# A change to a kernel

A Trainium2 kernel in raw Bass. Each change is traced through the code before it is run; then its result is given, and at the end why.

## The inputs

From the reference program:

~~~python
D_MODEL = 1024
BATCH = 1
SEQ = 512
DEPTH = 1
D_CONV = 1024
CONV_K = 31
D_RNN = 1280
LRU_HEADS = 16
LRU_BLOCK = D_RNN // LRU_HEADS
LRU_CONV_K = 4
LRU_C = 8.0
D_FF = ((int(math.ceil(8 * D_MODEL / 3)) + 255) // 256) * 256
IN_SPLITS = (2 * D_CONV, D_RNN, D_RNN, D_MODEL, D_MODEL)
D_IN = sum(IN_SPLITS)
EPS = 1e-6
D_FF_2 = 2816
N_MOD = 9
GLA_HEADS = 4
GLA_DK = D_MODEL // 2
GLA_DV = D_MODEL
GLA_HK = GLA_DK // GLA_HEADS
GLA_HV = GLA_DV // GLA_HEADS
GLA_RANK = 16
GLA_TAU = 16.0
GLA_CHUNK = 64
FOX_HEADS = 16
FOX_HD = D_MODEL // FOX_HEADS
FOX_W = FOX_HEADS * FOX_HD
Q_BLOCK = 128
SPLITS = (GLA_DK, GLA_DK, GLA_DV, GLA_RANK, GLA_DV, FOX_W, FOX_W, FOX_W, FOX_HEADS, D_MODEL, D_MODEL)
IN_COLS = 2 * GLA_DK + 2 * GLA_DV + GLA_RANK + 3 * FOX_W + FOX_HEADS + 2 * D_MODEL
_drawn_inputs = setup_inputs
def setup_inputs(seed=0):
    out = dict(first_inputs(seed))
    for name, value in second_inputs(seed + 1).items():
        if name != "x":
            out[name + "_2"] = value
    return out
def setup_inputs(seed=0):
    import zlib
    import numpy as np
    out = dict(_drawn_inputs(seed))
    spreads = {}
    factors = {'norm1_g': 4.742,
     'b_in': 2.683,
     'conv_dw_b': 10.443,
     'conv_ln_g': 28.54,
     'conv_ln_b': 29.64,
     'conv_b_out': 20.989,
     'lru_conv_b': 3.307,
     'lru_ba': 29.467,
     'lru_bx': 25.29,
     'norm2_g': 11.569,
     'norm_f_g': 2.668,
     'g_post_2': 3.064,
     'b_a_2': 4.912,
     'b_f_2': 52.408,
     'g_gla_2': 64.879,
     'w_pb_2': 4.3}
    for name, (base, spread) in spreads.items():
        noise = np.random.default_rng([zlib.crc32(name.encode()), seed]).standard_normal(out[name].shape)
        drawn = base * np.exp(spread * noise) if base else spread * noise
        out[name] = __import__('jax').numpy.asarray(drawn.astype(out[name].dtype))
    for name, factor in factors.items():
        out[name] = (out[name] * factor).astype(out[name].dtype)
    return out
~~~

## The kernel

This version passes the check below. Parts that the changes do not touch are left out, as marked.

~~~python
from contextlib import ExitStack
import concourse.bass as bass
from concourse import mybir
F32 = mybir.dt.float32
F32R = mybir.dt.float32r
I32 = mybir.dt.int32
U8 = mybir.dt.uint8
ACT = mybir.ActivationFunctionType
ALU = mybir.AluOpType
AX_X = mybir.AxisListType.X
ds = bass.ds
P = 128
T = 512
D = 1024
KD = D // P
D_RNN = 1280
KR = D_RNN // P
# ... lines 18 to 20 left out
FA, FB = 12, 10
PAD, LPAD = TAPS - 1, LTAPS - 1
EPS = 1e-6
GLA_HEADS, GLA_V = 4, 256
FOX_HEADS, FOX_HD = 16, 64
# ... lines 26 to 31 left out
def make_plan():
# ... lines 33 to 39 left out
    for name, panels, tiles in order:
# ... lines 41 to 44 left out
    p, t, panels, tiles = plan["rv"]
# ... lines 46 to 52 left out
COLS = {}
NCOLS = 0
# ... lines 55 to 59 left out
    COLS[_n] = (NCOLS, _c)
    NCOLS += _c
FILL_A = {n: 8 * i for i, n in enumerate(["h1", "u2", "mix", "hf1", "hf2", "hmix2", "ob", "hf3"])}
FILL_B = {}
# ... lines 64 to 66 left out
    FILL_B[_n] = _b
    _b += _c
NORM = {n: i for i, n in enumerate(["n1", "ln", "n2", "nf", "post1", "pre2", "post2", "pre3", "post3"])}
# ... lines 70 to 79 left out
def build(nc, stream, ada, xT, cols_d, consts_d, masks_d, wa2_d, out, spill_ga, spill_gb, spill_rv):
    ctx = ExitStack()
    with ctx:
# ... lines 83 to 91 left out
        b_hi = sb("b_hi", [P, FA, T], F32R)
        b_lo = sb("b_lo", [P, FA, T], F32R)
        U_ST, X_ST = PAD + T, LPAD + T
        XR0 = (KD + 1) * U_ST
        X0 = XR0 + (KR + 1) * X_ST
        S0 = X0 + KR * T
        G_END = S0 + 9 * T
        G = sb("G", [P, G_END])
        sq = sb("sq", [P, 2, T])
        tmp = sb("tmp", [P, 2, T])
        cols = sb("cols", [P, NCOLS])
        consts = sb("consts", [P, 2, P])
        ones = sb("ones", [P, P])
# ... lines 105 to 109 left out
        lru_c = sb("lru_c", [P, 2, 10])
        lru_t = sb("lru_t", [P, 4, 10])
        ident = consts[:, 0, :]
        tri = consts[:, 1, :]
        def col(name, k):
            at, n = COLS[name]
            return cols[:, at + k:at + k + 1] if isinstance(k, int) else cols[:, ds(k + at, 1)]
        def tiles(at, n):
            return G[:, at:at + n * T].rearrange("p (n t) -> p n t", t=T)
        X = tiles(X0, KD)
        U = G[:, 0:XR0].rearrange("p (n t) -> p n t", t=U_ST)
        XR = G[:, XR0:X0].rearrange("p (n t) -> p n t", t=X_ST)
# ... lines 122 to 128 left out
        Y = tiles(0, KD)
        A5 = [AR[:, 0, :], AR[:, 1, :], G[:, KD * T:(KD + 1) * T], sq[:, 0, :], sq[:, 1, :]]
        ADA = G[:, 0:ADA_SLOTS * D].rearrange("p (n t) -> p n t", t=D)
        ADA_SUM = G[:, KD * T + 2 * D:KD * T + 3 * D]
        SIL = tiles(KD * T + 3 * D, 2)
        QK = tiles(0, 8)
        LA = tiles(8 * T, 4)
        VA = G[:, 12 * T:20 * T].rearrange("p (n t) -> p n t", t=D)
        B0 = X0 + KD * T
        BC, KC, EE, EB, KQ, AD = (G[:, B0 + i * T:B0 + (i + 1) * T] for i in range(6))
# ... lines 139 to 141 left out
        LT = tiles(B0, 5)
        wa2 = G[0:16, B0 + 5 * T:B0 + 6 * T]
        RESET, LOW = sq[:, 0, :], sq[:, 1, :]
        E2 = [KC, EE]
        ONH = G[:, 0:8 * T].rearrange("p (h t e) -> p h t e", h=GLA_HEADS, e=GLA_V)
        R2 = G[:, B0:B0 + 8 * T].rearrange("p (n t) -> p n t", t=D)
        VB = VA
        OB = G[:, 0:8 * T].rearrange("p (n t) -> p n t", t=D)
# ... lines 150 to 156 stand in the diff
        bank = [ctx.enter_context(nc.psum_tensor(f"bank{i}", [P, T], F32)) for i in range(6)]
        pair = ctx.enter_context(nc.psum_tensor("bank6", [P, 2 * T], F32))
        bank += [pair[:, 0:T], pair[:, T:2 * T]]
        ADA_ACC = pair[:, :]
        AUX, BCAST = bank[4], bank[5]
# ... lines 162 to 167 left out
        b_val, b_hi_w, opb = sem("b_val"), sem("b_hi_w"), sem("opb")
        ld_x = [sem(f"ld_x_{i}") for i in range(4)]
        ld_c, ld_m, ld_w2, ld_ga, ld_gb, ld_x2 = (sem(f"ld_{n}") for n in ("c", "m", "w2", "ga", "gb", "x2"))
        vchain = sem("vchain")
        achain = sem("achain")
        const_ready = sem("const_ready")
        sq_ready = sem("sq_ready")
        sq_summed = sem("sq_summed")
        pair_ready = sem("pair_ready")
# ... lines 177 to 190 left out
        lam_e, silc = sem("lam_e"), sem("silc")
# ... lines 192 to 205 left out
        gate2 = sem("gate2")
# ... lines 207 to 211 left out
        class Steps:
            def __init__(self, eng, s):
                self.eng, self.s, self.n, self.i, self.per = eng, s, 0, None, 0
            def next(self, ins):
                self.n += 1
                ins.then_inc(self.s, 1)
                self.eng.wait_ge(self.s, self.n if self.i is None else self.i * self.per + self.n)
# ... lines 219 to 224 left out
            def begin(self, i, per):
                self.i, self.per, self.at = i, per, self.n
            def end(self, turns):
                assert self.n - self.at == self.per, (self.n - self.at, self.per)
                self.n += self.per * (turns - 1)
                self.i = None
        def wait_used(eng, name, i, s):
            eng.wait_ge(used, i * per_turn(name)[0] + (PLAN[name][0] + s + 1 + SRING))
        def wait_evac(eng, name, i, j):
            t = PLAN[name][1] + j
            eng.wait_ge(evac[t % 4], i * per_turn(name)[1] + (t // 4 + 2))
        def bank_of(name, j):
            return bank[(PLAN[name][1] + j) % 4]
        def evac_of(name, j):
            return evac[(PLAN[name][1] + j) % 4]
        block = ctx.enter_context(nc.Block())
        @block.sync
        def _(sp):
            def load(base, i, s):
                p = base + s
                sp.wait_ge(lo_done, i * 8 + (p + 1))
                src = stream[p] if isinstance(i, int) else stream[ds(i * 8 + p, 1)].rearrange("a p c -> p (a c)")
                sp.dma_start(raw[:, p % RING, :], src).then_inc(raw_landed[p % RING], 16)
# ... lines 248 to 273 left out
            for k in range(KD):
                sp.wait_ge(x_ready, X_FINAL + k + 1)
                sp.dma_start(out[:, k, :], X[:, k, :]).then_inc(out_done, 16)
            sp.wait_ge(out_done, 16 * KD)
        @block.gpsimd
        def _(pool):
# ... lines 280 to 291 left out
            def add_pairs(norm):
                for j in range(4):
                    pool.wait_ge(sq_ready, 8 * norm + 2 * j + 2)
                    pool.tensor_tensor(PAIRS[:, j, :], SQ8[:, 2 * j, :], SQ8[:, 2 * j + 1, :], ALU.add)\
                        .then_inc(pair_ready, 1)
            def add_up(norm, k):
                pool.wait_ge(sq_ready, 8 * norm + k + 1)
                if k == 1:
                    pool.tensor_tensor(SQ_ACC, sq[:, 0, :], sq[:, 1, :], ALU.add).then_inc(sq_summed, 2)
                else:
                    pool.wait_ge(sq_summed, 8 * norm + k)
                    pool.tensor_tensor(SQ_ACC, SQ_ACC, sq[:, k % 2, :], ALU.add).then_inc(sq_summed, 1)
            pool.wait_ge(const_ready, 1)
            at = 0
            for norm, stage, K in (("n1", "win", 0), ("n2", "mix", KD), ("post1", "dn2b", FB), ("pre2", "qka", 0),
                                   ("post2", "wout", KD),
                                   ("pre3", "gu3a", 0), ("post3", "dn3b", FB)):
                if K:
                    for k in range(1, KD - 1):
                        to = min(PLAN[stage][0] + ((k + 1) * K - 1) // 4 + 1 + AHEAD, NPANELS)
                        low_run(at, to)
                        add_up(NORM[norm], k)
                        at = to
# ... lines 315 to 321 stand in the diff
                        to = PLAN[stage][0] + 8 * (k + 4)
                        low_run(at, to)
                        at = to
# ... lines 325 to 327 left out
                        pool.tensor_tensor(SQ_ACC, U[:, 0, PAD:U_ST] if k == 1 else SQ_ACC, U[:, k, PAD:U_ST], ALU.add)\
# ... lines 329 to 331 left out
        def _(act):
            own = Steps(act, achain)
            def split(name, i, s):
# ... lines 335 to 340 left out
                act.activation(whi[:, p % SRING, :], raw[:, p % RING, :], ACT.Copy).then_inc(hi_done, 1)
            def tick(name, i, s, n=2):
                for x in range(s, s + n):
                    split(name, i, x + AHEAD)
            def square(norm, k, value):
                if 8 * norm + k - 1 > 0:
                    act.wait_ge(sq_summed, 8 * norm + k - 1)
                act.activation(sq[:, k % 2, :], value, ACT.Square).then_inc(sq_ready, 1)
            def pair_square(k, value):
                act.activation(SQ8[:, k, :], value, ACT.Square).then_inc(sq_ready, 1)
            def round_a(fill, val, shift=None, name=None):
                for k in range(KD):
                    if k in (0, 5, 6, 7):
                        tick(name, 0, max(k - 4, 0), 1)
                    act.wait_ge(a_val, val + k + 1)
                    if shift is None:
                        act.activation(a_hi[:, k, :], tmp[:, k % 2, :], ACT.Copy).then_inc(a_hi_w, 1)
                    else:
                        act.activation(a_hi[:, k, :], tmp[:, k % 2, :], ACT.Identity, bias=shift(k)).then_inc(a_hi_w, 1)
# ... lines 360 to 369 left out
            def gates_turn(name, i, begun=0):
                for pr in range(2):
# ... lines 372 to 374 left out
                    act.activation(SIL[:, pr, :], bank_of(name, 2 * pr)[:, :], ACT.Silu)\
                       .then_inc(evac_of(name, 2 * pr), 1)
                    wide_tick(name, i, 2 * pr + 1)
                    wait_evac(act, name, i, 2 * pr + 1)
                    act.activation(b_hi[:, ds(i * 2 + pr, 1), :].rearrange("p a t -> p (a t)"), tmp[:, pr, :],
                                   ACT.Copy).then_inc(b_hi_w, 1)
            def ffn_down(name, K, norm, copy):
                for m in range(KD):
                    packed_tick(name, m, K)
                    if copy:
                        wait_used(act, name, 0, ((m + 1) * K - 1) // 4)
                        act.activation(Y[:, m, :], bank_of(name, m)[:, :], ACT.Copy).then_inc(evac_of(name, m), 1)
# ... lines 387 to 389 left out
            def ffn(n, norm):
# ... lines 391 to 393 left out
                ffn_down(f"dn{n}b", FB, norm, False)
            for j in range(4):
                act.dma_start(X[:, 2 * j:2 * j + 2, :], xT[:, 2 * j:2 * j + 2, :]).then_inc(ld_x[j], 16)
            act.dma_start(consts[:, :, :], consts_d).then_inc(ld_c, 16)
            act.dma_start(cols[:, :], cols_d).then_inc(ld_c, 16)
            act.dma_start(G[:, 0:8 * P], masks_d.rearrange("p a b -> p (a b)")).then_inc(ld_m, 16)
            act.wait_ge(const_ready, 1)
            for k in range(KD):
                if k % 2 == 0:
                    act.wait_ge(ld_x[k // 2], 16)
                pair_square(k, X[:, k, :])
            act.wait_ge(ld_c, 32)
            own.next(act.activation(lru_t[:, 0, :], cols[:, COLS["lru_lambda"][0]:COLS["lru_lambda"][0] + KR], ACT.Abs))
            act.activation(lru_t[:, 1, :], lru_t[:, 0, :], ACT.Exp, scale=-1.0).then_inc(lam_e, 1)
            act.activation(small[:, 7, 0:8], cols[:, COLS["c_2"][0]:COLS["c_2"][0] + 8], ACT.Silu).then_inc(silc, 1)
            for s in range(AHEAD):
                split("win", 0, s)
            round_a("h1", 0, name="win")
# ... lines 412 to 453 left out
            def lru_gates(half, some=range(5)):
                name = f"gates{half}"
                for m in some:
                    if half:
                        act.wait_ge(lru_done, m + 1)
                    for w in range(2):
# ... lines 460 to 465 left out
                        act.activation(R5[:, m, :] if w == 0 else IG[:, n % 2, :], bank_of(name, o)[:, :], ACT.Sigmoid,
                                       bias=col("lru_bx" if w else "lru_ba", n)).then_inc(evac_of(name, o), 1)
            def lru_decay(half):
                for m in range(5):
                    n = 5 * half + m
                    wait_evac(act, f"gates{half}", 0, 2 * m)
                    act.activation(A5[m], R5[:, m, :], ACT.Exp, scale=lru_c[:, 0, n:n + 1]).then_inc(achain, 1)
                    own.n += 1
                    act.wait_ge(achain, own.n)
                    act.activation(R5[:, m, :], R5[:, m, :], ACT.Tanh, scale=lru_c[:, 1, n:n + 1]).then_inc(decay, 1)
# ... lines 476 to 529 left out
            def softplus_step(func, scale, bias):
                for h in range(5):
                    rows = slice(0, P) if h < 4 else slice(32, 48)
                    src = LT[rows, h, :] if func != ACT.Abs else (LA[rows, h, :] if h < 4 else LOW[rows, :])
# ... lines 534 to 614 left out
            def keep_qk(i, j):
                act.activation(QF[:, j % 4, :], bank_of("qkb", j)[:, :], ACT.Copy,
                               scale=FOX_HD ** -0.5 if j % 2 == 0 else 1.0).then_inc(evac_of("qkb", j), 1)
# ... lines 618 to 625 left out
            for m in range(KD):
                act.wait_ge(b_val, m + 1)
                act.activation(b_hi[:, m, :], tmp[:, m % 2, :], ACT.Copy).then_inc(b_hi_w, 1)
            def fox_turn(i, next_qk):
                for u in range(17):
                    if u < 16:
                        n = (u % 4 + 1) * P
                        act.wait_ge(fox_m, i * 16 + (u + 1))
                        act.wait_ge(fox_t, i * 16 + (u + 1))
                        act.activation(PR[:, u % 2, 0:n], bank[6 + u % 2][:, 0:n], ACT.Exp,
                                       bias=small[:, 6, u % 4:u % 4 + 1], accum_out=small[:, 5, u % 4:u % 4 + 1])\
                           .then_inc(fox_p, 1)
                    if u:
                        w = u - 1
                        n = (w % 4 + 1) * P
                        act.wait_ge(fox_t, i * 16 + (w + 3))
                        act.wait_ge(fox_o, i * 16 + (w + 1))
# ... lines 643 to 648 stand in the diff
                    for j in (6, 7):
                        wait_used(act, "qkb", i, 2 * j + 1)
                        keep_qk(i, j)
            with act.Fori(0, FOX_HEADS // 4 - 1) as i:
                fox_turn(i, True)
# ... lines 654 to 674 stand in the diff
                act.activation(Y[:, m, :], bank_of("wout", m)[:, :], ACT.Copy).then_inc(evac_of("wout", m), 1)
                wait_evac(act, "wout", 0, m)
                square(NORM["post2"], m, Y[:, m, :])
            for k in range(KD):
                act.wait_ge(x_ready, 2 * KD + k + 1)
                pair_square(k, X[:, k, :])
            round_a("hf3", 48, lambda k: mods[:, 48 + k:49 + k], "gu3a")
            ffn(3, NORM["post3"])
        @block.tensor
        def _(pe):
            def panel(name, i, s, ks, out_ps, ops, first, last, q0=0, done=True, ready=None):
                p = PLAN[name][0] + s
                pe.wait_ge(lo_done, i * per_turn(name)[0] + (p + 1 + RING))
                hi, lo = ops
                for q, k in enumerate(ks):
                    if ready:
                        pe.wait_ge(ready[0], ready[1] + k + 1)
                    c = slice((q0 + q) * P, (q0 + q + 1) * P)
                    w_hi, w_lo = whi[:, p % SRING, c], wlo[:, p % SRING, c]
                    pe.matmul(out_ps, w_hi, hi[:, k, :], start=first and q == 0, stop=False)
                    pe.matmul(out_ps, w_lo, hi[:, k, :], start=False, stop=False)
                    mm = pe.matmul(out_ps, w_hi, lo[:, k, :], start=False, stop=last and q == len(ks) - 1)
                if done:
                    mm.then_inc(used, 1)
            def bank_free(name, i, j):
                t = PLAN[name][1] + j
                pe.wait_ge(evac[t % 4], i * per_turn(name)[1] + (t // 4 + 1))
            OPA, OPB = (a_hi, a_lo), (b_hi, b_lo)
# ... lines 703 to 708 left out
            def stage8(name, ops, ready, fill, turns):
                with pe.Fori(0, turns) as i:
                    for j in range(4):
                        tile8(name, i, j, ops, ready, fill, j == 0)
# ... lines 713 to 748 left out
            def sum_tile(k, value, done):
                for tt in range(4):
                    mm = pe.matmul(AUX[:, tt:tt + 1], value[:, tt * P:(tt + 1) * P], ones[:, 0:1],
                                   start=(k == 0 and tt == 0), stop=(k == KD - 1 and tt == 3), skip_group_check=True)
                if done is not None:
                    mm.then_inc(done, 1)
            def sum_up(norm):
                pe.wait_ge(sq_summed, 8 * norm + KD - 1)
                sum_tile(0, SQ_ACC, None)
                sum_square(norm, KD - 1)
            def sum_square(norm, k):
                pe.wait_ge(sq_ready, 8 * norm + k + 1)
                sum_tile(k, sq[:, k % 2, :], sq_summed)
            def sum_pairs(n, norm):
                for j in range(4):
                    pe.wait_ge(pair_ready, 4 * n + j + 1)
                    for tt in range(4):
                        mm = pe.matmul(AUX[:, tt:tt + 1], PAIRS[:, j, tt * P:(tt + 1) * P], ones[:, 0:1],
                                       start=(j == 0 and tt == 0), stop=(j == 3 and tt == 3), skip_group_check=True)
                    mm.then_inc(sq_summed, 2)
            def sum_both(k):
                pe.wait_ge(sq_ready, 8 * NORM["nf"] + k + 1)
                for tt in range(4):
# ... lines 772 to 778 stand in the diff
                for half, K in (("a", FA), ("b", FB)):
                    name = f"gu{n}{half}"
                    turns = K // 2
                    with_ada = 0 if not ada_mods else (6 if half == "a" else 3)
                    if with_ada:
                        m0 = 0 if half == "a" else 6
                        def ada_sum(turns_done):
                            pe.wait_ge(ada_used, turns_done * 8 + (8 * m0 + ADA_SLOTS))
                            for j in range(8):
                                mm = pe.matmul(AUX[:, 8 + j:9 + j], ADA_SUM[:, j * P:(j + 1) * P], ones[:, 0:1],
                                               start=(j == 0), stop=(j == 7), skip_group_check=True)
                            mm.then_inc(ada_psum, 1)
# ... lines 791 to 804 left out
                    for m in range(KD):
                        tile_packed(name, m, K, OPB, opb, FILL_B[f"ffn{n}{half}"])
                        if n == 1 and half == "b" and m:
                            sum_both(m - 1)
                if n == 1:
                    sum_both(KD - 1)
# ... lines 811 to 818 stand in the diff
            def sum_two(s):
                for k in (2 * s, 2 * s + 1):
                    if k < KD:
                        sum_square(NORM["ln"], k)
                if s == 5:
                    broadcast(3)
# ... lines 825 to 834 left out
            def lru_gates(half):
                name = f"gates{half}"
                for o in range(10):
# ... lines 838 to 840 left out
                    pe.wait_ge(opb, FILL_B["xb"] + 5 * half + ks[-1] + 1)
# ... lines 842 to 848 left out
                tile8("convo1", 0, m, OPA, opa, FILL_A["u2"], False)
            for m in range(KD):
                tile_packed("lruo", m, KR, OPB, opb, FILL_B["yb"])
# ... lines 852 to 865 stand in the diff
                pe.wait_ge(lo_done, i * per_turn(name)[0] + (p + 1 + RING))
                for j in range(4):
                    if k == 0:
                        bank_free(name, i, j)
                    c = slice(j * P, (j + 1) * P)
                    out_ps = bank_of(name, j)[:, :]
# ... lines 872 to 874 left out
                    mm = pe.matmul(out_ps, lo[:, k, c], w_hi, start=False, stop=k == KD - 1)
                mm.then_inc(used, 1)
# ... lines 877 to 889 left out
            with pe.Fori(0, GLA_HEADS) as i:
                def wait_in(what):
                    pe.wait_ge(gla_in, i * len(GLA_IN) + (GLA_IN.index(what) + 2))
# ... lines 893 to 898 left out
                def wait_cp(what):
                    pe.wait_ge(gla_cp, i * len(GLA_CP) + (GLA_CP.index(what) + 2))
                def wait_exp(what):
                    pe.wait_ge(gla_exp, i * len(GLA_EXP) + (GLA_EXP.index(what) + 2))
# ... lines 903 to 905 left out
                for c in range(4):
                    cc = slice(c * P, (c + 1) * P)
                    mm = pe.matmul(bank[6][:, cc], KC[:, cc], q_h[:, cc], start=True, stop=True)
                mm.then_inc(gla_mm, 1)
                for l in range(1, 8):
# ... lines 911 to 913 left out
                    for c in range(4):
                        cc = slice(c * P, (c + 1) * P)
                        mm = pe.matmul(bank[6 + l % 2][:, cc], KQ[:, cc], KQ[:, cc], start=True, stop=True)
                    mm.then_inc(gla_mm, 1)
# ... lines 918 to 920 left out
                pe.matmul(bank[6][:, 0:3 * P], KQ[:, 0:P], QX[:, 0:3 * P], start=True, stop=True).then_inc(gla_mm, 1)
# ... lines 922 to 928 left out
                for t in range(4):
                    out_ps = bank[4 + t // 2][:, t % 2 * GLA_V:(t % 2 + 1) * GLA_V]
                    for j in range(t + 1):
                        a = AD[:, t * P:(t + 1) * P] if j == t else AO[:, place[j, t] * P:(place[j, t] + 1) * P]
                        mm = pe.matmul(out_ps, a, VA[:, j, ds(i * GLA_V, GLA_V)], start=j == 0, stop=j == t)
                    if t % 2:
                        mm.then_inc(gla_mm, 1)
# ... lines 936 to 938 left out
            for m in range(KD):
                if m >= 2:
                    pe.wait_ge(b_val, m - 1)
                for t in range(4):
                    mm = pe.transpose(bank[6 + m % 2][:, t * P:(t + 1) * P],
# ... lines 944 to 949 stand in the diff
                    n = (t + 1) * P
                    r = slice(FOX_HD * (h % 2), FOX_HD * (h % 2 + 1))
                    s_ps = bank[6 + u % 2][:, 0:n]
                    pe.wait_ge(fox_p, i * 16 + (u + 1))
                    if t == 0:
                        pe.wait_ge(fox_nf, i * 4 + (h + 1))
                        wait_evac(pe, "qkb", i, h // 2 * 2)
                        wait_evac(pe, "qkb", i, h // 2 * 2 + 1)
                    pe.matmul(s_ps, QF[r, 2 * (h // 2), t * P:(t + 1) * P], QF[r, 2 * (h // 2) + 1, 0:n],
                              start=True, stop=False)
                    pe.matmul(s_ps, ONES_R[32:64, :], NFH[32:64, h % 2, 0:n], start=False, stop=True)\
                      .then_inc(fox_s, 1)
                scores(0)
                scores(1)
                for u in range(16):
                    h, t = u // 4, u % 4
                    pe.wait_ge(fox_p, i * 16 + (u + 3))
                    pe.wait_ge(fox_out, i * 16 + (u + 1))
                    for j in range(t + 1):
                        c = slice(j * P, (j + 1) * P)
                        mm = pe.transpose(bank[4 + u % 2][:, c], PR[:, u % 2, c], ident)
                    mm.then_inc(fox_t, 1)
                    if u < 14:
                        scores(u + 2)
                    if next_qk:
                        j = 4 + u // 4
                        if u % 4 == 0:
                            bank_free("qkb", i, j)
# ... lines 978 to 983 stand in the diff
                                       VB[:, j, ds(i * (4 * FOX_HD) + h * FOX_HD, FOX_HD)],
                                       start=j == 0, stop=j == t)
                    mm.then_inc(fox_o, 1)
            with pe.Fori(0, FOX_HEADS // 4 - 1) as i:
                fox_turn(i, True)
            fox_turn(FOX_HEADS // 4 - 1, False)
            pe.wait_ge(fox_out, 64 + 2)
# ... lines 991 to 1009 stand in the diff
        def _(dve):
            own = Steps(dve, vchain)
            stat = [0]
            filled = {"a": 0, "b": 0}
            def settle():
                for s, n in ((opa, filled["a"]), (opb, filled["b"])):
# ... lines 1016 to 1033 left out
            def norm_stat(norm):
                dve.wait_ge(sq_summed, 8 * (norm + 1))
                rsqrt(AUX[:, 0:4], 4, 1.0 / D)
                diagonal(small[:, 1, :])
                dve.wait_ge(bc_ready, stat[0])
# ... lines 1039 to 1046 left out
            def operand_a(fill, scale, shift=None):
                for k in range(KD + 1):
                    if k < KD:
                        if k > 1:
                            dve.wait_ge(opa, FILL_A[fill] + k - 1)
                        dve.scalar_tensor_tensor(out=tmp[:, k % 2, :], in0=X[:, k, :], scalar=scale(k), in1=BCAST[:, :],
                                                 op0=ALU.mult, op1=ALU.mult).then_inc(a_val, 1)
                    if k:
                        lo_a(fill, k - 1, shift)
                filled["a"] = FILL_A[fill] + KD
# ... lines 1057 to 1067 left out
            def gate_pair(name, i, pr, at):
                wait_evac(dve, name, i, 2 * pr)
                wait_used(dve, name, i, 5 + 2 * pr)
                dve.wait_ge(opb, i * 2 + (at + pr - 1))
                dve.tensor_tensor(tmp[:, pr, :], SIL[:, pr, :], bank_of(name, 2 * pr + 1)[:, :], ALU.mult)\
                   .then_inc(evac_of(name, 2 * pr + 1), 1)
                dve.wait_ge(b_hi_w, i * 2 + (at + pr + 1))
                dve.tensor_tensor(b_lo[:, ds(i * 2 + pr, 1), :].rearrange("p a t -> p (a t)"), tmp[:, pr, :],
                                  b_hi[:, ds(i * 2 + pr, 1), :].rearrange("p a t -> p (a t)").bitcast(F32),
                                  ALU.subtract).then_inc(opb, 1)
# ... lines 1078 to 1087 left out
            def ffn(n, with_ada):
                for half, K in (("a", FA), ("b", FB)):
# ... lines 1090 to 1122 left out
                    for m in range(KD):
                        if n > 1 and half == "a":
                            break
                        acc = X if n == 1 else Y
# ... lines 1127 to 1129 left out
                        dve.tensor_tensor(acc[:, m, :], acc[:, m, :], bank_of(name, m)[:, :], ALU.add)\
                           .then_inc(evac_of(name, m), 1)
            dve.memset(ones[:, :], 1.0).then_inc(vchain, 1)
# ... lines 1133 to 1138 left out
                dve.memset(small[:, 4, 0:1], 0.0).then_inc(s, 1)
                dve.wait_ge(s, 1)
            dve.memset(small[:, 5, 0:1], 0.0).then_inc(const_ready, 1)
# ... lines 1142 to 1149 stand in the diff
            dve.wait_ge(ld_m, 16)
# ... lines 1151 to 1173 stand in the diff
                for k in range(lo, hi):
                    src = U[:, ds(m + 1, 1), k:k + T].rearrange("p a t -> p (a t)")
                    wk = cols[:, ds(m + (COLS["conv_dw_w"][0] + 8 * k), 1)]
                    acc = odd if k % 2 else even
                    if k == 0:
                        ins = dve.tensor_scalar(acc, src, wk, cols[:, ds(m + COLS["conv_dw_b"][0], 1)],
                                                ALU.mult, ALU.add)
                    elif k == 1:
# ... lines 1182 to 1186 left out
                    if k == TAPS - 1:
                        own.all()
                        dve.tensor_tensor(dst, even, tmp[:, 0, :], ALU.add).then_inc(conv_done, 1)
                        dve.wait_ge(conv_done, m + 1)
            with dve.Fori(0, 2) as i:
                own.begin(i, TAPS)
                for pr in range(4):
                    j = pr % 2
                    dve.wait_ge(evac[2 * j + 1], i * 2 + (pr // 2 + 2))
                    dve.scalar_tensor_tensor(
                        out=U[:, ds(i * 4 + (pr + 1), 1), PAD:U_ST].rearrange("p a t -> p (a t)"), in0=bank[2 * j][:, :],
                        scalar=cols[:, ds(i * 8 + (COLS["b_in"][0] + 2 * pr), 1)], in1=R5[:, j, :],
                        op0=ALU.add, op1=ALU.mult).then_inc(evac[2 * j], 1)
# ... lines 1200 to 1205 stand in the diff
                own.end(KD - 2)
            def lru_conv(m):
                wait_evac(dve, "win", 0, 16 + m)
                dst, acc = XR[:, m, LPAD:X_ST], bank[6 + m % 2][:, :]
                for k in range(LTAPS):
                    src = XR[:, m + 1, k:k + T]
                    if k == 0:
                        ins = dve.tensor_scalar(acc, src, col("lru_conv_w", m), col("lru_conv_b", m), ALU.mult, ALU.add)
# ... lines 1214 to 1218 left out
                dve.tensor_copy(b_hi[:, m, :], dst).then_inc(b_hi_w, 1)
                dve.wait_ge(b_hi_w, m + 1)
                dve.tensor_tensor(b_lo[:, m, :], dst, b_hi[:, m, :].bitcast(F32), ALU.subtract).then_inc(opb, 1)
# ... lines 1222 to 1229 left out
            for k in range(KD):
                dve.tensor_tensor(U[:, k, PAD:U_ST], U[:, k, PAD:U_ST], BCAST[:, :], ALU.subtract).then_inc(centred, 1)
# ... lines 1232 to 1240 left out
            def lru_variance(half):
                for m in range(5):
# ... lines 1243 to 1246 left out
                    dve.scalar_tensor_tensor(out=R5[:, m, :], in0=tmp[:, 0, :], scalar=1.0, in1=R5[:, m, :],
                                             op0=ALU.add, op1=ALU.mult).then_inc(var_ready, 1)
            def lru_scan(half, m):
# ... lines 1250 to 1255 left out
                dve.tensor_tensor(RG[:, n, :], tmp[:, 1, :], RG[:, n, :], ALU.mult).then_inc(lru_done, 1)
                dve.wait_ge(lru_done, n + 1)
                dve.tensor_copy(b_hi[:, n, :], RG[:, n, :]).then_inc(b_hi_w, 1)
                dve.wait_ge(b_hi_w, KR + n + 1)
                dve.tensor_tensor(b_lo[:, n, :], RG[:, n, :], b_hi[:, n, :].bitcast(F32), ALU.subtract)\
                   .then_inc(opb, 1)
            def conv_out(half, m):
# ... lines 1263 to 1266 left out
                dve.scalar_tensor_tensor(out=g, in0=bank_of(f"convo{half}", m)[:, :], scalar=col("conv_b_out", 4 * half + m),
                                         in1=g, op0=ALU.add, op1=ALU.mult).then_inc(evac_of(f"convo{half}", m), 1)
            norm_stat(NORM["ln"])
            for k in range(KD + 1):
                if k < KD:
                    if k > 1:
                        dve.wait_ge(opa, FILL_A["u2"] + k - 1)
                    dve.scalar_tensor_tensor(out=tmp[:, k % 2, :], in0=U[:, k, PAD:U_ST], scalar=col("conv_ln_g", k),
                                             in1=BCAST[:, :], op0=ALU.mult, op1=ALU.mult).then_inc(a_val, 1)
# ... lines 1276 to 1458 left out
            for m in range(KD + 1):
                if m < KD:
                    dve.wait_ge(oa_t, m + 1)
                    if m >= 2:
                        dve.wait_ge(opb, FILL_B["oa"] + m - 1)
                    dve.tensor_scalar(tmp[:, m % 2, :], bank[6 + m % 2][:, :], col("g_gla_2", m), None, ALU.mult)\
                       .then_inc(b_val, 1)
                if m:
# ... lines 1467 to 1474 stand in the diff
                    dve.tensor_scalar(NFH[32:64, h % 2, :], FHL[32:64, :].bitcast(F32),
                                      small[32:64, 7, ds(i * 4 + h, 1)], None, ALU.mult).then_inc(fox_nf, 1)
                def maximum(u):
                    t = u % 4
                    s_ps = bank[6 + u % 2]
                    dve.wait_ge(fox_s, i * 16 + (u + 1))
                    own.next(dve.tensor_tensor(s_ps[:, t * P:(t + 1) * P], s_ps[:, t * P:(t + 1) * P], tri, ALU.add))
# ... lines 1482 to 1488 stand in the diff
                for u in range(16):
                    h, t = u // 4, u % 4
# ... lines 1491 to 1494 left out
                    dve.wait_ge(fox_o, i * 16 + (u + 3))
                    own.next(dve.reciprocal(small[:, 1, u % 2:u % 2 + 1], small[:, 5, t:t + 1]))
# ... lines 1497 to 1521 stand in the diff
                    dve.tensor_tensor(b_lo[:, m - 1, :], tmp[:, (m - 1) % 2, :], b_hi[:, m - 1, :].bitcast(F32),
                                      ALU.subtract).then_inc(opb, 1)
            filled["a"], filled["b"] = FILL_A["ob"] + KD, FILL_B["merged"] + KD
            norm_stat(NORM["post2"])
            residual(1)
            norm_stat(NORM["pre3"])
# ... lines 1528 to 1565 left out
def kernel(**inputs):
# ... lines 1567 to 1582 left out
    w2 = v["w_in_2"][0]
# ... lines 1584 to 1610 left out
    cols = np.concatenate(columns, 1)
# ... lines 1612 to 1625 left out
    args.append(nc.dram_tensor("spill_rv", (P, 4 * KD, T), F32, kind="Internal").ap())
# ... lines 1627 to 1630 left out
~~~

## The check

Each version is built for the chip and then run in the instruction-level simulator with its race detector on. The run must end, and the outputs must be finite and agree with the reference within bounds. A version can fail by a data race, a semaphore race, a deadlock, NaN or inf, wrong values, a read of memory that it has not written, or a refusal by the build. The simulator fills memory that was never written with NaN and refuses most reads of bytes that still belong to an earlier tile.

## Change 1, to the kernel above

~~~diff
--- before.py
+++ after.py
@@ -150,7 +150,11 @@
         QF = tiles(8 * T, 4)
         PR, PT = tiles(B0, 2), tiles(B0 + 2 * T, 2)
         FHL, FLO, NFH, ONES_R = b_lo[:, 9, :], b_lo[32:48, 10, :], b_hi[:, 8:10, :], b_lo[:, 8, 0:P]
-        GA2, GB2 = tiles(12 * T, KD), tiles(B0, KD)
+        GA2, PA7 = tiles(12 * T, KD), tiles(B0 + 4 * T, 7)
+        def gb2(m):
+            return QF[:, m, :] if m < 4 else tiles(B0, 4)[:, m - 4, :]
+        def pa_out(m):
+            return PA7[:, m, :] if m < 7 else sq[:, 0, :]
         assert B0 + 11 * T <= G_END and 20 * T <= X0
         SQ8, PAIRS = tiles(8 * T, KD), tiles(16 * T, 4)
         SQ_ACC = tmp[:, 1, :]
@@ -315,7 +319,8 @@
                 else:
                     to = PLAN[stage][0] + (AHEAD if at else 0)
                     low_run(at, to)
-                    add_pairs(NORM[norm])
+                    if norm != "n1":
+                        add_pairs(NORM[norm])
                     at = to
                 if stage == "win":
                     for k in range(1, KD - 1):
@@ -643,6 +648,8 @@
                         act.activation(PT[:, w % 2, 0:n], bank[4 + w % 2][:, 0:n], ACT.Copy).then_inc(fox_pt, 1)
                     if next_qk and u < 16 and u % 2 == 0:
                         tick("qkb", i, 8 + u // 2, 1)
+                    if not next_qk and u < 16 and u % 4 < 3:
+                        tick("pa", 0, 3 * (u // 4) + u % 4, 1)
                     if next_qk and u in (9, 11):
                         keep_qk(i, 4 + u // 10)
                 if next_qk:
@@ -654,21 +661,23 @@
             fox_turn(FOX_HEADS // 4 - 1, False)
             act.wait_ge(fox_o, 4 * FOX_HEADS + 2)
             act.dma_start(GA2[:, :, :], spill_rv[:, 2 * KD:3 * KD, :]).then_inc(ld_ga, 16)
-            act.dma_start(GB2[:, :, :], spill_rv[:, 3 * KD:4 * KD, :]).then_inc(ld_gb, 16)
+            act.dma_start(QF[:, :, :], spill_rv[:, 3 * KD:3 * KD + 4, :]).then_inc(ld_gb, 16)
+            act.dma_start(tiles(B0, 4), spill_rv[:, 3 * KD + 4:4 * KD, :]).then_inc(ld_gb, 16)
             for m in range(KD):
                 act.wait_ge(ob_t, m + 1)
                 act.activation(a_hi[:, m, :], bank[6 + m % 2][:, :], ACT.Copy).then_inc(a_hi_w, 1)
+                if m % 2:
+                    tick("pa", 0, 12 + m // 2, 1)
             act.wait_ge(ld_ga, 32)
-            for m in range(KD):
-                tick("pa", 0, 2 * m)
-                act.activation(GA2[:, m, :], GA2[:, m, :], ACT.Sigmoid).then_inc(gate2, 1)
-            act.wait_ge(ld_gb, 32)
-            for m in range(KD):
-                act.activation(GB2[:, m, :], GB2[:, m, :], ACT.Sigmoid).then_inc(gate2, 1)
-            for m in range(KD):
-                tick("pb", 0, 2 * m)
-                act.wait_ge(b_val, KD + m + 1)
-                act.activation(b_hi[:, m, :], tmp[:, m % 2, :], ACT.Copy).then_inc(b_hi_w, 1)
+            act.wait_ge(ld_gb, 48)
+            for m in range(KD + 1):
+                if m < KD:
+                    act.activation(GA2[:, m, :], GA2[:, m, :], ACT.Sigmoid).then_inc(gate2, 1)
+                    act.activation(gb2(m), gb2(m), ACT.Sigmoid).then_inc(gate2, 1)
+                    tick("pb", 0, 2 * m)
+                if m:
+                    act.wait_ge(b_val, KD + m)
+                    act.activation(b_hi[:, m - 1, :], tmp[:, (m - 1) % 2, :], ACT.Copy).then_inc(b_hi_w, 1)
             for m in range(KD):
                 tick("wout", 0, 2 * m)
                 wait_used(act, "wout", 0, 2 * m + 1)
@@ -772,7 +781,11 @@
                     mm = pe.matmul(AUX[:, 2 * tt:2 * tt + 2], sq[:, k % 2, tt * P:(tt + 1) * P], one_g2[:, k, :],
                                    start=(k == 0 and tt == 0), stop=(k == KD - 1 and tt == 3), skip_group_check=True)
                 mm.then_inc(sq_summed, 1)
-            def broadcast(n, src=tmp[:, 0, :], dst=BCAST):
+            def keep_warm(n):
+                for _ in range(n):
+                    pe.matmul(bank[7][:, 0:P], ones[:, :], ones[:, :], start=True, stop=True)
+            def broadcast(n, src=tmp[:, 0, :], dst=BCAST, warm=0):
+                keep_warm(warm)
                 pe.wait_ge(st_ready, n)
                 pe.matmul(dst[:, :], ones[:, :], src, start=True, stop=True).then_inc(bc_ready, 1)
             def ffn(n, norm, ada_mods, fill):
@@ -811,8 +824,10 @@
                 else:
                     sum_up(norm)
             pe.wait_ge(const_ready, 1)
+            keep_warm(14)
             sum_pairs(0, "n1")
-            broadcast(1)
+            broadcast(1, warm=12)
+            keep_warm(12)
             wide_stage("win", OPA, opa, FILL_A["h1"], 9)
             def win_turn(i, halves=(0, 1), beside=None):
                 wide_turn("win", i, OPA, opa, FILL_A["h1"], halves, beside)
@@ -852,14 +867,18 @@
             for m in range(KD):
                 tile8("mix", 0, m, OPA, opa, FILL_A["mix"], m == 0)
             sum_up(NORM["n2"])
-            broadcast(4)
+            broadcast(4, warm=12)
+            keep_warm(12)
             ffn(1, NORM["nf"], True, FILL_A["hf1"])
-            broadcast(5)
+            broadcast(5, warm=22)
             broadcast(6, src=sq[:, 0, :], dst=bank[6])
+            keep_warm(6)
             ffn(2, NORM["post1"], False, FILL_A["hf2"])
-            broadcast(7)
+            broadcast(7, warm=12)
+            keep_warm(26)
             sum_pairs(1, "pre2")
-            broadcast(8)
+            broadcast(8, warm=12)
+            keep_warm(12)
             def row_panel(name, i, k, ops):
                 hi, lo = ops
                 p = PLAN[name][0] + k
@@ -944,6 +963,11 @@
                                       ONH[:, m // 2, t, m % 2 * P:(m % 2 + 1) * P], ident)
                 mm.then_inc(oa_t, 1)
             pe.wait_ge(ld_v, 32)
+            def pa_panel(p):
+                if p % 2 == 0:
+                    bank_free("pa", 0, p // 2)
+                h = p % 2
+                panel("pa", 0, p, range(4 * h, 4 * h + 4), bank_of("pa", p // 2)[:, :], OPB, h == 0, h == 1)
             def fox_turn(i, next_qk):
                 def scores(u):
                     h, t = u // 4, u % 4
@@ -978,6 +1002,10 @@
                         k = 2 * (u % 4)
                         panel("qkb", i, 8 + u // 2, (k, k + 1), bank_of("qkb", j)[:, :], OPA, u % 4 == 0, u % 4 == 3,
                               q0=k % 4, done=u % 2 == 1)
+                    elif u % 4 < 3:
+                        if u == 0:
+                            pe.wait_ge(opb, FILL_B["oa"] + KD)
+                        pa_panel(3 * (u // 4) + u % 4)
                     pe.wait_ge(fox_pt, i * 16 + (u + 3))
                     for j in range(t + 1):
                         mm = pe.matmul(bank[4 + u % 2][:, 0:FOX_HD], PT[:, u % 2, j * P:(j + 1) * P],
@@ -991,19 +1019,20 @@
             for m in range(KD):
                 if m >= 2:
                     pe.wait_ge(opa, FILL_A["ob"] + m - 1)
-                else:
-                    pe.wait_ge(opb, FILL_B["oa"] + KD)
                 for t in range(4):
                     mm = pe.transpose(bank[6 + m % 2][:, t * P:(t + 1) * P], OB[:, t, m * P:(m + 1) * P], ident)
                 mm.then_inc(ob_t, 1)
-            stage8("pa", OPB, opb, FILL_B["oa"], 2)
+                if m % 2:
+                    pa_panel(12 + m // 2)
             stage8("pb", OPA, opa, FILL_A["ob"], 2)
             for m in range(KD):
                 tile8("wout", 0, m, OPB, opb, FILL_B["merged"], m == 0)
             sum_up(NORM["post2"])
-            broadcast(9)
+            broadcast(9, warm=12)
+            keep_warm(26)
             sum_pairs(2, "pre3")
-            broadcast(10)
+            broadcast(10, warm=12)
+            keep_warm(12)
             ffn(3, NORM["post3"], False, FILL_A["hf3"])
             broadcast(11)
         @block.vector
@@ -1142,8 +1171,9 @@
             dve.wait_ge(ld_c, 32)
             for s in ld_x:
                 dve.wait_ge(s, 16)
-            norm_stat(NORM["n1"])
-            operand_a("h1", lambda k: col("norm1_g", k))
+            for j in range(4):
+                dve.wait_ge(sq_ready, 2 * j + 2)
+                dve.tensor_tensor(PAIRS[:, j, :], SQ8[:, 2 * j, :], SQ8[:, 2 * j + 1, :], ALU.add).then_inc(pair_ready, 1)
             own.next(dve.memset(one_g2[:, :, 0:1], 1.0))
             g = cols[:, COLS["norm_f_g"][0]:COLS["norm_f_g"][0] + KD]
             own.next(dve.tensor_tensor(one_g2[:, :, 1], g, g, ALU.mult))
@@ -1151,23 +1181,8 @@
             own.next(dve.tensor_copy(masks[:, :, :].rearrange("p a b -> p (a b)"), G[:, 0:8 * P]))
             own.next(dve.memset(U[:, :, 0:PAD], 0.0))
             own.next(dve.memset(XR[:, :, 0:LPAD], 0.0))
-            dve.wait_ge(lam_e, 1)
-            w, w2, acc = (lru_t[:, r, :] for r in (0, 2, 3))
-            e = lru_t[:, 1, :]
-            own.next(dve.tensor_scalar(w2, e, 2.0, None, ALU.add))
-            own.next(dve.reciprocal(acc, w2))
-            own.next(dve.tensor_tensor(w, e, acc, ALU.mult))
-            own.next(dve.tensor_tensor(w2, w, w, ALU.mult))
-            own.next(dve.tensor_scalar(acc, w2, 1.0 / 17, 1.0 / 15, ALU.mult, ALU.add))
-            for n in (13, 11, 9, 7, 5, 3, 1):
-                own.next(dve.tensor_tensor(acc, acc, w2, ALU.mult))
-                own.next(dve.tensor_scalar(acc, acc, 1.0 / n, None, ALU.add))
-            own.next(dve.scalar_tensor_tensor(out=acc, in0=acc, scalar=2.0, in1=w, op0=ALU.mult, op1=ALU.mult))
-            lam = cols[:, COLS["lru_lambda"][0]:COLS["lru_lambda"][0] + KR]
-            own.next(dve.tensor_scalar(w, lam, -1.0, 0.0, ALU.mult, ALU.max))
-            own.next(dve.tensor_tensor(w, w, acc, ALU.add))
-            own.next(dve.tensor_scalar(lru_c[:, 0, :], w, -8.0, None, ALU.mult))
-            own.next(dve.tensor_scalar(lru_c[:, 1, :], w, 8.0, None, ALU.mult))
+            norm_stat(NORM["n1"])
+            operand_a("h1", lambda k: col("norm1_g", k))
             def conv_taps(m, lo, hi):
                 dst = U[:, ds(m, 1), PAD:U_ST].rearrange("p a t -> p (a t)")
                 even, odd = bank[6][:, :], bank[7][:, :]
@@ -1200,6 +1215,23 @@
                     dve.wait_ge(evac[2 * j], i * 2 + (pr // 2 + 2))
                     conv_taps(i, 8 * pr, min(8 * pr + 8, TAPS))
                 own.end(2)
+            dve.wait_ge(lam_e, 1)
+            w, w2, acc = (lru_t[:, r, :] for r in (0, 2, 3))
+            e = lru_t[:, 1, :]
+            own.next(dve.tensor_scalar(w2, e, 2.0, None, ALU.add))
+            own.next(dve.reciprocal(acc, w2))
+            own.next(dve.tensor_tensor(w, e, acc, ALU.mult))
+            own.next(dve.tensor_tensor(w2, w, w, ALU.mult))
+            own.next(dve.tensor_scalar(acc, w2, 1.0 / 17, 1.0 / 15, ALU.mult, ALU.add))
+            for n in (13, 11, 9, 7, 5, 3, 1):
+                own.next(dve.tensor_tensor(acc, acc, w2, ALU.mult))
+                own.next(dve.tensor_scalar(acc, acc, 1.0 / n, None, ALU.add))
+            own.next(dve.scalar_tensor_tensor(out=acc, in0=acc, scalar=2.0, in1=w, op0=ALU.mult, op1=ALU.mult))
+            lam = cols[:, COLS["lru_lambda"][0]:COLS["lru_lambda"][0] + KR]
+            own.next(dve.tensor_scalar(w, lam, -1.0, 0.0, ALU.mult, ALU.max))
+            own.next(dve.tensor_tensor(w, w, acc, ALU.add))
+            own.next(dve.tensor_scalar(lru_c[:, 0, :], w, -8.0, None, ALU.mult))
+            own.next(dve.tensor_scalar(lru_c[:, 1, :], w, 8.0, None, ALU.mult))
             with dve.Fori(2, KD) as i:
                 own.begin(i - 2, TAPS)
                 conv_taps(i, 0, TAPS)
@@ -1467,8 +1499,11 @@
                     dve.wait_ge(b_hi_w, FILL_B["oa"] + m)
                     dve.tensor_tensor(b_lo[:, m - 1, :], tmp[:, (m - 1) % 2, :], b_hi[:, m - 1, :].bitcast(F32),
                                       ALU.subtract).then_inc(opb, 1)
+            def keep_pa(m):
+                wait_used(dve, "pa", 0, 2 * m + 1)
+                dve.tensor_copy(pa_out(m), bank_of("pa", m)[:, :]).then_inc(evac_of("pa", m), 1)
             dve.wait_ge(ld_f, 16)
-            with dve.Fori(0, FOX_HEADS // 4) as i:
+            def fox_turn(i, with_pa):
                 def forget_sums(h):
                     if h >= 2:
                         dve.wait_ge(fox_s, i * 16 + 4 * (h - 1))
@@ -1482,7 +1517,6 @@
                     own.next(dve.tensor_reduce(small[:, 0, u % 2:u % 2 + 1], s_ps[:, 0:(t + 1) * P], AX_X, ALU.max))
                     dve.tensor_scalar(small[:, 6, t:t + 1], small[:, 0, u % 2:u % 2 + 1], -1.0, None, ALU.mult)\
                        .then_inc(fox_m, 1)
-                own.begin(i, 16 * 3)
                 forget_sums(0)
                 maximum(0)
                 maximum(1)
@@ -1497,25 +1531,30 @@
                     dve.tensor_scalar(OB[:, t, ds(i * (4 * FOX_HD) + h * FOX_HD, FOX_HD)],
                                       bank[4 + u % 2][:, 0:FOX_HD], small[:, 1, u % 2:u % 2 + 1], None, ALU.mult)\
                        .then_inc(fox_out, 1)
-                own.end(FOX_HEADS // 4)
+                    if with_pa and u in (1, 4, 6, 9, 12, 14):
+                        keep_pa((1, 4, 6, 9, 12, 14).index(u))
+            with dve.Fori(0, FOX_HEADS // 4 - 1) as i:
+                own.begin(i, 16 * 3)
+                fox_turn(i, False)
+                own.end(FOX_HEADS // 4 - 1)
+            fox_turn(FOX_HEADS // 4 - 1, True)
             for m in range(KD):
                 dve.wait_ge(a_hi_w, FILL_A["ob"] + m + 1)
                 dve.tensor_tensor(a_lo[:, m, :], bank[6 + m % 2][:, :], a_hi[:, m, :].bitcast(F32), ALU.subtract)\
                    .then_inc(opa, 1)
-            for m in range(KD):
-                wait_used(dve, "pa", 0, 2 * m + 1)
-                dve.wait_ge(gate2, m + 1)
-                dve.tensor_tensor(GA2[:, m, :], bank_of("pa", m)[:, :], GA2[:, m, :], ALU.mult)\
-                   .then_inc(evac_of("pa", m), 1)
+                if m == 4:
+                    keep_pa(6)
+            keep_pa(7)
             for m in range(KD + 1):
                 if m < KD:
+                    dve.wait_ge(gate2, 2 * m + 2)
+                    wait_evac(dve, "pa", 0, m)
+                    own.next(dve.tensor_tensor(GA2[:, m, :], pa_out(m), GA2[:, m, :], ALU.mult))
                     wait_used(dve, "pb", 0, 2 * m + 1)
-                    dve.wait_ge(gate2, KD + m + 1)
                     dve.wait_ge(opb, FILL_B["merged"] + m - 1)
-                    dve.tensor_tensor(tmp[:, m % 2, :], bank_of("pb", m)[:, :], GB2[:, m, :], ALU.mult)\
+                    dve.tensor_tensor(tmp[:, m % 2, :], bank_of("pb", m)[:, :], gb2(m), ALU.mult)\
                        .then_inc(evac_of("pb", m), 1)
                     wait_evac(dve, "pb", 0, m)
-                    wait_evac(dve, "pa", 0, m)
                     dve.tensor_tensor(tmp[:, m % 2, :], tmp[:, m % 2, :], GA2[:, m, :], ALU.add).then_inc(b_val, 1)
                 if m:
                     dve.wait_ge(b_hi_w, FILL_B["merged"] + m)
~~~

### Trace

1. The diff, hunk by hunk.
 - Views: `GB2` goes. `PA7` (G from B0+4T, 7 tiles), `gb2(m)` and `pa_out(m)` arrive.
 - Pool: `add_pairs` is skipped for "n1".
 - Act, fox turn: "pa" ticks in the last turn.
 - Act, after fox: two `ld_gb` loads (QF and B0..B0+4T), a merged sigmoid and rounding loop, `gate2` interleaved.
 - PE: `keep_warm(n)` writes bank 7, called around broadcasts.
 - PE: `pa_panel`, twelve panels in the last fox turn and four among the OB transposes; `stage8("pa")` goes.
 - DVE start: the four "n1" pair adds; `norm_stat`/`operand_a` for n1 move after the mask copy and the U and XR memsets.
 - DVE: the `lru_c` arithmetic moves between the two conv loops.
 - DVE: `keep_pa`, `fox_turn(i, with_pa)`, merge loop over `pa_out`, `gb2`, `gate2`.

2. View arithmetic. X0 + KD·T = B0, and G_END = X0 + 10T + 9T = X0 + 19T = B0 + 11T. `PA7` ends at B0+4T+7T = B0+11T, so it fits exactly. `PR` and `PT` occupy B0..B0+4T and do not meet `PA7`. In bounds.

3. Pair adds for n1: `dve.wait_ge(sq_ready, 2 * j + 2)` precedes `tensor_tensor(PAIRS[:, j, :], SQ8[:, 2 * j, :], ...)`. Act increments `sq_ready` once per `pair_square`, so j = 0 waits for 2 and j = 3 for 8. `pair_ready` reaches 4, and PE's `sum_pairs(0, "n1")` waits 1..4. Pool's later `add_pairs` gives 5..8 for `sum_pairs(1, ...)`. The counts agree. Both inputs start at partition 0, and all operands are SBUF, so the instruction is legal.

4. What do the DVE instructions now placed before `norm_stat(NORM["n1"])` write? In order after the pair adds: `one_g2` memset, `one_g2` product, wait on `ld_m`, masks copy from G[0:8P], `memset(U[:, :, 0:PAD])`, `memset(XR[:, :, 0:LPAD])`. Each is wrapped in `own.next`, which increments and waits on `vchain` alone. U and XR are views of the same G as SQ8 and PAIRS, so columns must be worked out.
 With 31 taps and 4 taps (CONV_K, LRU_CONV_K): PAD = 30, LPAD = 3, U_ST = 542, X_ST = 515. XR0 = 9·542 = 4878. X0 = 4878 + 11·515 = 10543. The kept assertion `20 * T <= X0` (10240 <= 10543) is consistent.
 SQ8 = G[4096:8192]. PAIRS = G[8192:10240], tiles at 8192, 8704, 9216, 9728.

5. U memset against SQ8. U row n has its pad at 542n..542n+30; n = 8 gives 4336..4366, inside SQ8 tile 0. Its last reader is now DVE's own pair add j = 0, several instructions earlier on the same queue. Act's writes are covered by the `sq_ready` waits. The `own.next` waits on `vchain` between that read and the memset order the two, and there is no cross-engine hazard here. This one closes.

6. XR memset against SQ8 and PAIRS. XR row n has its pad at 4878 + 515n, three columns wide.
 - n = 0: 4878..4881, SQ8; n = 6: 7968..7971, SQ8. Readers are DVE only.
 - n = 7: 8483..8486, PAIRS tile 0.
 - n = 8: 8998..9001, PAIRS tile 1.
 - n = 9: 9513..9516, PAIRS tile 2.
 - n = 10: 10028..10031, PAIRS tile 3.
 So the memset zeroes three columns in each of the four PAIRS tiles.

7. Who reads PAIRS, and does the memset wait for that reader? PE's `sum_pairs` does `pe.wait_ge(pair_ready, 4 * n + j + 1)`, then `pe.matmul(AUX[:, tt:tt + 1], PAIRS[:, j, tt * P:(tt + 1) * P], ...)` for four tt, then `mm.then_inc(sq_summed, 2)`. For n = 7 the offset in tile 0 is 291, within tt = 2; n = 10 is offset 300 of tile 3, also tt = 2. These bytes are really read.
 The signal that PE has finished is `sq_summed` = 8. Before the change, `norm_stat` with `dve.wait_ge(sq_summed, 8 * (norm + 1))` came ahead of both memsets and supplied that order. Now `norm_stat(NORM["n1"])` stands after the XR memset.
 Could another wait supply it? DVE's waits between the pair adds and the memset are `sq_ready` (from Act), `vchain` (its own) and `ld_m` (a DMA issued by Act at the start). None descends from a PE matmul. The Trainium skill's overview says engines run in parallel and synchronise only through semaphores, so PE's read and this write are unordered. The DVE program is printed continuously here, so no omitted line holds a wait.

8. Consequence: if the memset lands first, tokens at those columns lose partial squares and the norm is off for them; if PE is first, values are right. The detector condition, a write and a read of G by two engines with no order, holds either way. The added `keep_warm(14)` before `sum_pairs` delays PE, which makes an actual overlap more likely.

9. `keep_warm` at the start: PE waits `const_ready` first, and `ones` was written by the same DVE earlier. Bank 7 is next used by conv taps, which follow `evac` waits on later win tiles. For the call before `broadcast(5)`, `ADA_ACC` spans bank 7 and its reader lies in omitted lines; undecided.

10. The `lru_c` move: it needs `lam_e` and precedes the second conv loop; the first printed users, `lru_decay`'s activations, come later. Step counts remain outside `begin`/`end`, so the assertion of `Steps.end` is met.

11. Last fox turn: Act ticks 3·(u//4) + u%4 give 0..11, then 12..15 in the transpose loop, matching `pa_panel`. `keep_pa(0)` after u = 1 waits for panel 1, issued at PE's u = 1. Tile 5 needs panel 11, issued at u = 14, and `keep_pa(5)` comes after u = 14. DVE's `fox_out` for u comes before the keep, so PE is not held up by it. PE's `bank_free` for tile 4 needs tile 0 evacuated, long done. `own` counts 48 per turn in the loop of three and then run on plainly. No cycle found.

12. Merge: `gate2` increments alternate GA2, gb2, so `2 * m + 2` covers both. `ld_gb` rises from 16 to 48 with two loads. `b_hi` 0..7 is rewritten only after `b_val`, which DVE raises after `keep_pa(7)` and its `wait_used` on pa's last panel. This closes on the printed lines.

13. Weighing: the XR memset over PAIRS is unordered with PE's `sum_pairs` on every schedule and comes near the very start, ahead of anything else open. The bank 7 question is only possible and later. Forecast: a data race reported between the DVE memset of XR's pads and PE's reads of PAIRS.

Verdict before the run: it fails with a data race (chance of passing: 4 in 100).

### Result

The version failed with a data race.

~~~text
RaceCondition: Single-core race (core 0)
WRITE(G) without proper synchronization with prior op READ(G) which is PE instruction #17, but this WRITE is only synchronized with PE instructions through #0.
Prior Instruction I-4346 :  PE Matmult out=[dt.float32@bank4_set+2:[[512, 128], [1, 1]]] in=[dt.float32@ones_set:[[128, 128], [1, 1]], dt.float32@G_set+8448:[[20271, 128], [1, 128]]] start_tensor_calc=False stop_tensor_calc=False tile_size=(128, 128) tile_position=(0, 0) 
Current Instruction I-12118 : DVE Memset wait:S[vchain]>=5 out=[dt.float32@G_set+4878:[[20271, 128], [515, 11], [1, 3]]] mode=Const constant=0  update:S[vchain]++1
~~~

## Trying a fix

Steps 6 and 7 found it. PE #17 is 14 warm matmuls plus tt = 0, 1, 2; `G_set+8448` is PAIRS tile 0 at tt = 2. The DVE memset from 4878, step 515, reaches 8483..8486. Its `vchain` wait covers no PE read.

~~~diff
--- before.py
+++ after.py
@@ -1181,4 +1181,5 @@
             own.next(dve.tensor_copy(masks[:, :, :].rearrange("p a b -> p (a b)"), G[:, 0:8 * P]))
             own.next(dve.memset(U[:, :, 0:PAD], 0.0))
+            dve.wait_ge(sq_summed, 8)
             own.next(dve.memset(XR[:, :, 0:LPAD], 0.0))
             norm_stat(NORM["n1"])
~~~

The fourth `sum_pairs` group raises `sq_summed` to 8 after the last read of PAIRS, so the memset follows all four tiles. PE needs only the pair adds, already issued, so no cycle forms; `norm_stat` waits for the same count next, and no semaphore count changes. The U memset stops below PAIRS and needs nothing. What remains is a later fault that this early one hid: bank 7 under `keep_warm`, or the reused G tiles in the last fox turn. Chance of passing: 82 in 100.

The patched version passed the check.

The run confirms the repair in the simulator; the patched version was not run on a chip. It cures the fault: the XR memset now follows PE's four `sum_pairs` groups. It gives up the overlap of this memset with those sums. The pair adds, mask copy and U memset stay ahead of the wait, as the change wanted. No other printed place needs the wait. The run does not prove each hunk alone. The later fault that the try named as remaining did not appear in it.

## Why change 1 failed

Two engines that touch the same bytes, one of them writing, need a semaphore wait that follows the first access. The message asks for this, and the Trainium skill's overview agrees: engines synchronise only through semaphores. Before the change, the `sq_summed` wait in `norm_stat(NORM["n1"])` stood ahead of the memset.

A chip could be harmed: a memset landing first zeroes partial squares of three tokens per `PAIRS` tile, making the norm wrong.

The trace in hindsight. Steps 6 and 7 decided it, and they hold: the pad columns inside `PAIRS`, then the absence, between the pair adds and the memset, of any DVE wait on `sum_pairs`.

Step 9 left open the `ADA_ACC` reader of bank 7, which lies in left-out lines; the patched version keeps those `keep_warm` calls and passed, which clears that doubt in the simulator only. Step 8's remark that `keep_warm(14)` makes overlap likelier is an inference that no run tested. The code checked in steps 11 and 12 stands unchanged in the patched version, which met no deadlock and no race there.

To carry over. When a wait-bearing call such as `norm_stat` is moved below writes that go through another view of the same buffer, compute the column ranges of the views and check that each write is still ordered after the other engines' last accesses to the columns it covers.
